# A change to a kernel

A Trainium2 kernel in raw Bass. Each change is traced through the code before it is run; then its result is given, and at the end why.

## The inputs

From the reference program:

~~~python
D_MODEL = 1024
BATCH = 1
SEQ = 256
DEPTH = 2
N_META = 16
BLOCK = 128
PAD = BLOCK - N_META
MLA_HEADS = 8
MLA_NOPE = 64
MLA_ROPE = 32
MLA_QK = MLA_NOPE + MLA_ROPE
MLA_V = 64
Q_LORA = 384
KV_LORA = 256
ROPE_BASE = 10000.0
FOX_HEADS = 8
FOX_DIM = 64
CONV_WIDTH = 3
D_FF = 4 * D_MODEL
EPS = 1e-6
NEG = -1e30
N_EVEN = (DEPTH + 1) // 2
N_ODD = DEPTH // 2
ATTN_SPLITS = (Q_LORA, KV_LORA, MLA_ROPE, FOX_HEADS * FOX_DIM, FOX_HEADS * FOX_DIM, FOX_HEADS * FOX_DIM, FOX_HEADS)
ATTN_IN = Q_LORA + KV_LORA + MLA_ROPE + 3 * FOX_HEADS * FOX_DIM + FOX_HEADS
MIX_OUT = MLA_HEADS * MLA_V + FOX_HEADS * FOX_DIM
N_MIXERS = 2
N_ATTN_LAYERS = (DEPTH + 1) // 2
N_MLSTM_LAYERS = DEPTH // 2
DA_HEADS = 8
DA_HEAD_DIM = 64
DA_V_DIM = 2 * DA_HEAD_DIM
DA_PROJ = 3 * DA_HEADS * 2 * DA_HEAD_DIM
Q_BLOCK = 128
REL_BUCKETS = 32
REL_MAX_DIST = 128
ML_HEADS = 4
ML_V_DIM = D_MODEL // ML_HEADS
ML_QK_DIM = ML_V_DIM // 2
ML_CHUNK = 64
CONV_WIDTH_2 = 4
D_FF_2 = 4 * D_MODEL
def setup_inputs(seed=0):
    out = dict(first_inputs(seed))
    for name, value in second_inputs(seed + 1).items():
        if name != "x":
            out[name + "_2"] = value
    return out
def setup_inputs(seed=0):
    import zlib
    import numpy as np
    out = dict(_drawn_inputs(seed))
    spreads = {}
    factors = {'g_mix': 3.331,
     'g_mlp': 3.057,
     'g_cq': 8.0,
     'g_ckv': 8.0,
     'g_q_mla': 8.0,
     'g_k_mla': 8.0,
     'g_q_fox': 8.0,
     'g_k_fox': 8.0,
     'b_forget': 64.0,
     'attn_lambda_q1_2': 200.0,
     'attn_lambda_k1_2': 3.395,
     'attn_lambda_q2_2': 23.208,
     'mlstm_norm_2': 13.216,
     'mlstm_b_i_2': 200.0,
     'mlstm_conv_b_2': 200.0,
     'mlstm_head_norm_2': 128.321,
     'rel_bias_2': 4.664,
     'attn_norm_2': 8.0,
     'attn_lambda_k2_2': 8.0,
     'attn_subln_2': 8.0,
     'mlp_norm_2': 8.0,
     'mlstm_conv_w_2': 4.613}
    for name, (base, spread) in spreads.items():
        noise = np.random.default_rng([zlib.crc32(name.encode()), seed]).standard_normal(out[name].shape)
        drawn = base * np.exp(spread * noise) if base else spread * noise
        out[name] = __import__('jax').numpy.asarray(drawn.astype(out[name].dtype))
    for name, factor in factors.items():
        out[name] = (out[name] * factor).astype(out[name].dtype)
    return out
~~~

## The kernel

This version passes the check below. Parts that the changes do not touch are left out, as marked.

~~~python
from contextlib import ExitStack
import concourse.bass as bass
from concourse import mybir
F32 = mybir.dt.float32
F32R = mybir.dt.float32r
ALU = mybir.AluOpType
ACT = mybir.ActivationFunctionType
P = 128
D = 1024
KB = D // P
N_META, SEQ = 16, 256
T = N_META + SEQ
HALO = N_META - 2
# ... lines 14 to 17 left out
NEG = -1e30
# ... lines 19 to 21 left out
HEADS = 8
NOPE, ROPE, QK, DV = 64, 32, 96, 64
Q_LORA, KV_LORA = 384, 256
CQB, CKVB = Q_LORA // P, KV_LORA // P
FOX = 64
# ... lines 27 to 29 left out
S = SEQ
TS = S // P
BUCKETS = 32
# ... lines 33 to 36 left out
RAW = 4
# ... lines 38 to 50 left out
def shape_constants():
    import numpy as np
    f = np.float32
    pos = np.arange(T, dtype=f)
    freq = f(10000.0) ** (-np.arange(0, ROPE, 2, dtype=f) / f(ROPE))
    ang = (pos[:, None] * freq[None, :]).astype(f)
    cos, sin = np.cos(ang).T.astype(f), np.sin(ang).T.astype(f)
    mask = np.zeros((TQ, NT * TQ), f)
    mask[:, (NT - 1) * TQ:][np.triu_indices(TQ, 1)] = NEG
    dist = 2 * P - 1 - np.arange(3 * P - 1)
    onehot = np.zeros((BUCKETS + 1, 3 * P), f)
    for x, d in enumerate(dist):
        onehot[t5_bucket(np.array([d]))[0] if d >= 0 else BUCKETS, x] = 1.0
    return {
        "c_ident": np.eye(P, dtype=f),
        "c_cos": np.concatenate([cos, cos]),
        "c_sin": np.concatenate([-sin, sin]),
        "c_mask": mask,
        "c_onehot": onehot,
    }
# ... lines 71 to 105 left out
VEC_A = [("g_mix", 16, P), ("g_mlp", 16, P), ("g_cq", CQB, P), ("g_ckv", CKVB, P), ("conv_w", 24, P),
         ("g_q_mla", 1, QK), ("g_k_mla", 1, QK), ("g_q_fox", 1, FOX), ("g_k_fox", 1, FOX), ("b_forget", 1, HEADS)]
VEC_B = [("attn_norm_2", 8, P), ("attn_subln_2", 1, P), ("mlstm_norm_2", 8, P), ("mlstm_conv_w_2", 32, P),
# ... lines 109 to 111 left out
    at, n = {}, 0
    for name, r, _ in vecs:
        at[name] = n
        n += r
    return at, n
def build(nc, d, out):
    blocks, base = plan()
    n_blocks = len(blocks)
    B = {k: v[0] for k, v in base.items()}
    G = {k: v[1] for k, v in base.items()}
# ... lines 122 to 131 left out
    row_a, na = rows_of(VEC_A)
    row_b, nb = rows_of(VEC_B)
    FULL, HALOED, LAST = (0, T), (HALO, T - HALO), (N_META, S)
# ... lines 135 to 140 left out
    with ExitStack() as ctx:
        D_KEYS = 6
        HALF, O_ACT = D // 2, 384
        def sb(name, shape, dt=F32, at=ctx):
            return at.enter_context(nc.sbuf_tensor(name, shape, dt))
        def sem(name):
            return ctx.enter_context(nc.semaphore(name))
        PS = ctx.enter_context(nc.psum_tensor("PS", [P, 8, 512], F32))
        raw = [sb(f"raw{i}", [P, 2 * D]) for i in range(RAW)]
# ... lines 150 to 160 stand in the diff
        act_r, act_s = sb("act_r", [P, 2, T]), sb("act_s", [P, 2, T])
        tmp = sb("tmp", [P, 2, T])
# ... lines 163 to 167 left out
        with ExitStack() as s:
            hid2 = sb("hid2", [P, FB * 2 * (T - HALO)], F32R, s)
            hh, hl = (hid2, 0), (hid2, 1)
            h_tok, o_gain, o_sq = sb("h_tok", [P, TS, D], F32, s), sb("o_gain", [P, D], F32, s), sb("o_sq", [P, HALF], F32, s)
            o_tok, o_out = h[:, 0:TS * D].rearrange("p (a d) -> p a d", a=TS), h_tok
# ... lines 173 to 180 stand in the diff
            az = sb("az", [P, N_Z, NT * TQ], F32, s)
            asq, ars = sb("asq", [P, 4, T], F32, s), sb("ars", [P, 4, T], F32, s)
# ... lines 183 to 206 left out
        with ExitStack() as s:
            mz = sb("mz", [P, 2 * KB * S], F32, s)
            mqk, mt1 = sb("mqk", [P, KB * S], F32, s), sb("mt1", [P, KB * S], F32, s)
            mvt = sb("mvt", [P, TS, D], F32, s)
# ... lines 211 to 213 left out
            m_cut = sb("m_cut", [P, S], F32, s)
            m_e, m_p = sb("m_e", [P, 2, TS, S], F32, s), sb("m_p", [P, 2, TS, S], F32, s)
# ... lines 216 to 223 stand in the diff
            a_s a_max a_exp a_t a_pt a_o a_half a_on a_ot cc_w0 cc_acc cc_y
            d_rt d_rtok d_zero d_hi d_lo d_s d_max d_exp d_ratio d_first d_prob d_t d_pt d_o d_osq d_ss d_ln d_rs d_res lam_dot lam_exp lam_done
            ms_done mg_zero m_scaled mq_first mq_conv mq_conv_odd mq_odd_step mq_log mq_arg mq_exp mq_done ms_log ms_arg mg_abs mg_ln mg_rows mg_t mg_u
            m_arg m_w m_causal m_s m_pr m_nd m_abs m_dmax m_rden m_hn m_hsq m_ss m_ln m_rs m_out""".split()
        Z = {n: sem(n) for n in names}
        w_hi, w_lo, w_used, psum_read = Z["w_hi"], Z["w_lo"], Z["w_used"], Z["psum_read"]
        block = ctx.enter_context(nc.Block())
        def std(ap):
            return ap.rearrange("p (k c) -> p k c", k=KB)
        def raw_view(b):
            kind, g, j = blocks[b]
            r = raw[g % RAW]
            if kind == "std":
                return std(r[:, :])[:, :, j * P:(j + 1) * P]
            if kind == "flog":
                return std(r[:, 0:KB * HEADS])
            if kind == "gate":
                return r[:, 0:KB * 2 * ML_HEADS].rearrange("p (k a c) -> p k a c", k=KB, a=2)
            if kind == "half":
                return r[:, :].rearrange("p (k c) -> p k c", k=KB // 2)[:, :, j * 2 * P:(j + 1) * 2 * P]
            if kind == "tok":
                return std(r[:, :])[:, j * (KB // 2):(j + 1) * (KB // 2), :]
            if kind == "row":
                return r[:, j * D:(j + 1) * D].rearrange("p (k c) -> p k c", k=2)
            return r[:, 0:(CQB if kind == "uq" else CKVB) * 2 * P]
        def part_view(buf, b):
            kind = blocks[b][0]
            r = buf[b % RING]
            if kind == "std":
                return std(r[:, :])
            if kind == "flog":
                return std(r[:, :])[:, :, 0:HEADS]
            if kind == "gate":
                return std(r[:, :])[:, :, 0:64].rearrange("p k (a c) -> p k a c", a=2)[:, :, :, 0:ML_HEADS]
            if kind in ("half", "tok"):
                return r[:, :].rearrange("p (k c) -> p k c", k=KB // 2)
            if kind == "row":
                return r[:, :].rearrange("p (k c) -> p k c", k=2)
            return r[:, 0:(CQB if kind == "uq" else CKVB) * 2 * P]
        def half_view(view, half):
            n = view.shape[1] // 2
            return view[:, half * n:half * n + n]
        def at(buf, n, tok):
            if isinstance(buf, tuple):
                return buf[0][:, bass.ds(n * (2 * T) + (buf[1] + tok[0]), tok[1])]
            return buf[:, bass.ds(n * T + tok[0], tok[1])]
# ... lines 270 to 287 left out
        def gain(n, k):
            which, col = GAIN[n]
            return (vec_a if which == "a" else vec_b)[:, bass.ds(k + col, 1)]
# ... lines 291 to 294 left out
        def f32(ap):
            return ap.bitcast(F32)
        def kpn(w):
            return w.rearrange("(k p) n -> p k n", p=P)
# ... lines 299 to 302 left out
        def a_bank(o):
# ... lines 304 to 311 stand in the diff
        M_TAIL = 3
# ... lines 313 to 322 left out
        V_LAST = (6, 12, 16, 20)
        ROW_AT = (10, 13, 16, 19)
        S_AT = (11, 14, 17, 20)
        D_AT = (13, 16, 19, 22)
# ... lines 327 to 333 stand in the diff
        LATENT = {13: 4, 15: 2, 16: 3, 17: 0, 18: 1}
# ... lines 335 to 342 left out
        D_V_AT = (17, 19, 21, 23)
# ... lines 344 to 369 left out
        def a_tile(n):
            hd, i = n // NT, n % NT
            t0, rows = tiles96()[i]
            return hd, i, t0, rows, t0 + rows
        @block.sync
        def _(sp):
            def load(g, src, i=0, width=2 * P, kbs=KB):
                if g >= RAW:
                    sp.wait_ge(w_lo, i + (last_block[g - RAW] + 1))
                dst = raw[g % RAW][:, 0:kbs * width].rearrange("p (k c) -> p k c", k=kbs)
                sp.dma_start(dst, src).then_inc(raw_ready[g % RAW], 16)
            def linear(stage, w, cols):
                for n, c in enumerate(cols):
                    load(G[stage] + n, kpn(w)[:, :, c:c + 2 * P])
            def mlp(m):
                with sp.Fori(0, FB // 8) as i:
                    for jj in range(4):
                        load(G[f"up{m}"] + jj, kpn(UPW[m])[:, :, bass.ds(i * D + jj * 2 * P, 2 * P)], i * 8)
                if m == 3:
                    for g in range(16):
                        rows = slice(g % 8 * HALF, (g % 8 + 1) * HALF)
                        load(G["dn3"] + g, kpn(DNW[m][rows, :])[:, :, o_cols(g // 8)], width=4 * P, kbs=4)
                    return
                with sp.Fori(0, 2) as i:
                    for jj in range(8):
                        ng, kc = jj // 4, jj % 4
# ... lines 396 to 407 stand in the diff
                load(G[f"a_uq{p}"], kpn(d["w_uq"][0])[:, :, p * 2 * P:(p + 1) * 2 * P], kbs=CQB)
                load(G[f"a_ukv{p}"], kpn(d["w_ukv"][0])[:, :, p * 2 * P:(p + 1) * 2 * P], kbs=CKVB)
            for stage, rows in (("a_of", slice(KB // 2, KB)), ("a_om", slice(0, KB // 2))):
                for n in range(2):
                    load(G[stage] + n, kpn(d["w_out_attn"][0])[:, rows, n * 4 * P:(n + 1) * 4 * P], width=4 * P, kbs=KB // 2)
            mlp(0)
            linear("c_in", d["w_in_conv"][0], [*range(D, 3 * D, 2 * P), *range(0, D, 2 * P)])
            linear("c_out", d["w_out_conv"][0], range(0, D, 2 * P))
# ... lines 416 to 427 left out
            for a in range(TS):
                sp.wait_ge(Z["out_right"], a + 1)
                sp.dma_start(out[0, a * P:(a + 1) * P, O_ACT:D], o_out[:, a, O_ACT:D]).then_inc(Z["out_sent"], 16)
            sp.wait_ge(Z["out_sent"], 2 * 16 * TS)
        @block.scalar
        def _(act):
            A = nc.scalar.activation
            def split_hi(b, i=0, per=8):
                if b >= n_blocks:
                    return
                g = blocks[b][1]
                act.wait_ge(raw_ready[g % RAW], i * (16 * (per // 2 // RAW)) + 16 * (g // RAW + 1))
                if b >= RING:
                    act.wait_ge(w_used, i * per + (b - RING + 1))
                A(part_view(whi, b), raw_view(b), ACT.Copy).then_inc(w_hi, 1)
# ... lines 443 to 481 left out
            def mlp(m, tok):
                up, dn, c0 = f"up{m}", f"dn{m}", FB * m
                def up_blocks(i):
                    for j in range(8):
                        if m:
# ... lines 487 to 489 left out
                            A(act_r[:, j % 2, 0:S], tmp[:, j % 2, 0:S], ACT.Relu).then_inc(Z["relu_done"], 1)
                            act.wait_ge(Z["relu_done"], i * 8 + (c0 - FB + j + 1))
                        else:
                            act.wait_ge(w_used, i * 8 + (B[up] + j + 1))
# ... lines 494 to 510 left out
                with act.Fori(0, 2) as i:
                    for j in range(16):
                        if j < 15:
                            split_hi(B[dn] + j + RING, i, 16)
                        if j % 8 >= 6:
                            o = 2 * (j // 8) + j % 8 - 6
                            residual(2 * m + 2, o, tok, (Z["h_ready"], 8 * m + o + 1), i)
                    split_hi(B[dn] + 15 + RING, i, 16)
            def out_square(c, a):
                act.wait_ge(Z["out_y"], TS * c + a + 1)
                if 2 * c + a:
# ... lines 522 to 563 stand in the diff
            norm(0, FULL)
            def fox_square(u):
# ... lines 566 to 569 left out
            def mla_square(v):
                rows = QK if v % 4 < 2 else NOPE
                if v % 2:
                    act.wait_ge(w_used, B["a_uq0"] + v // 2 + 1)
                else:
                    act.wait_ge(Z["a_half"], v // 2 + 1)
                A(asq[0:rows, v % 4, :], PS[0:rows, a_bank(O["a_uk"] + v), 0:T], ACT.Square).then_inc(Z["hsq_ready"], 1)
            def head_rstd(u):
# ... lines 578 to 581 left out
                A(ars[:, u % 4, :], PS[:, MISC, 0:T], ACT.Ln, bias=eps[:, 0:1] if fox else 0.0,
                  scale=1.0 / FOX if fox else 1.0 / QK).then_inc(Z["hln"], 1)
                act.wait_ge(Z["hln"], u + 1)
                A(ars[:, u % 4, :], ars[:, u % 4, :], ACT.Exp, scale=-0.5).then_inc(Z["hrs"], 1)
# ... lines 586 to 589 left out
            def a_exp(n):
                hd, i, t0, rows, w = a_tile(n)
# ... lines 592 to 594 left out
                A(a_e[0:rows, n % 3, 0:w], a_sm[0:rows, n % 2, 0:w], ACT.Exp, bias=a_st[0:rows, 1, n:n + 1], scale=-1.0,
                  accum_out=a_st[0:rows, 2, n:n + 1]).then_inc(Z["a_exp"], 1)
            for j in range(A_LEAD):
                if 6 <= j:
                    head_rstd(j - 6)
# ... lines 600 to 606 stand in the diff
                if j in (8, 10):
                    a_values((j - 8) // 2)
                if j == 5:
                    act.wait_ge(Z["fg_abs"], 1)
                    A(fgate[:, 2, :], fgate[:, 1, :], ACT.Exp, scale=-1.0).then_inc(Z["fg_ln"], 1)
                    act.wait_ge(Z["fg_ln"], 1)
                    A(fgate[:, 2, :], fgate[:, 2, :], ACT.Ln, bias=1.0).then_inc(Z["fg_ln"], 1)
                if j == 7:
                    act.wait_ge(Z["fg_rows"], 2)
                    act.wait_ge(Z["pool_set"], 2)
                    act.dma_start(aq[FOX + 1:FOX + 2, :, :], fgate[:, 3, :]).then_inc(Z["fg_sent"], 16)
                    act.dma_start(ak[FOX:FOX + 1, :, :], fgate[:, 2, :]).then_inc(Z["fg_sent"], 16)
            for n in range(-1, N_A + 3):
# ... lines 620 to 624 left out
                if n >= 8 and (n - 8) % (2 * NT) == 0:
                    p = (n - 8) // (2 * NT)
                    act.wait_ge(Z["a_ot"], p + 1)
                    A(at(yh, (p + 4) % 8, FULL), PS[:, SIDE, 0:T], ACT.Copy).then_inc(Z["y_hi"], 1)
# ... lines 629 to 665 left out
            act.dma_start(rel_many, bass.AP(rel_dram.tensor, 0, [[0, P], [1, HEADS * 3 * P]])).then_inc(Z["rel_spread"], 16)
# ... lines 667 to 782 left out
            def m_read_values(hd):
# ... lines 784 to 786 left out
                for a in range(TS):
                    A(mvt[:, a, hd * ML_V:(hd + 1) * ML_V], PS[:, bank("m_in", V_LAST[hd] - 1 + a), 0:ML_V], ACT.Copy,
                      scale=m_rt[:, a:a + 1]).then_inc(Z["m_vread"], 1)
# ... lines 790 to 840 left out
                    act.dma_start(m_row[:, 0, :, :], bass.AP(row_dram.tensor, 0, [[0, P], [S, 2], [1, S]])).then_inc(Z["row_in"], 16)
# ... lines 842 to 893 left out
            act.dma_start(o_gain[:, :], bass.AP(d["v_rows_b"].tensor, row_b["final_norm_2"] * P, [[0, P], [1, D]]))\
# ... lines 895 to 909 left out
        def _(dve):
# ... lines 911 to 918 left out
            def stt(o, a, s, b, op0, op1):
                return V.scalar_tensor_tensor(out=o, in0=a, scalar=s, in1=b, op0=op0, op1=op1)
# ... lines 921 to 932 left out
            def split_lo(b, i=0, per=8):
                if b >= n_blocks:
                    return
                dve.wait_ge(w_hi, i * per + (b + 1))
                V.tensor_tensor(part_view(wlo, b), raw_view(b), f32(part_view(whi, b)), ALU.subtract).then_inc(w_lo, 1)
# ... lines 938 to 943 left out
            def low_part(n, k, tok, i=0):
                kk = i * 4 + k
                dve.wait_ge(Z["x_hi"], i * 4 + (8 * n + k + 1))
                stt(at(xl, kk, tok), at(h, kk, tok), gain(n, kk), f32(at(xh, kk, tok)), ALU.mult, ALU.subtract)\
                    .then_inc(Z["x_ready"], 1)
# ... lines 949 to 957 left out
                        V.tensor_tensor(tmp[:, j % 2, 0:S], PS[:, b, 0:S], at(h, j, tok), ALU.add).then_inc(Z["out_half"], 1)
# ... lines 959 to 965 left out
            def mlp(m, tok):
# ... lines 967 to 1011 left out
                with dve.Fori(0, 2) as i:
                    for j in range(16):
                        o = 2 * (j // 8) + j % 8 - 6
                        if j % 8 >= 6:
                            dve.wait_ge(w_used, i * 16 + (B[dn] + j + 1))
                            t = tmp[:, o % 2, 0:tok[1]]
                            if m:
                                halves(t, bank(dn, o)).then_inc(psum_read, 1)
                                dve.wait_ge(psum_read, i * 4 + (O[dn] + o + 1))
                                mul(t, t, rstd2[:, 0:S]).then_inc(Z["dn_scaled"], 1)
                                dve.wait_ge(Z["dn_scaled"], i * 4 + (KB * (m - 1) + o + 1))
# ... lines 1023 to 1025 left out
                            V.tensor_tensor(at(h, i * 4 + o, tok), tmp[:, o % 2, 0:tok[1]], at(h, i * 4 + o, tok), ALU.add)\
                                .then_inc(Z["h_ready"], 1)
# ... lines 1028 to 1040 left out
            def out_tile(c, a):
                if c == 0:
                    dve.wait_ge(w_used, B["dn3"] + 16)
                else:
                    dve.wait_ge(Z["out_sum"], a + 1)
                stt(o_tok[:, a, o_cols(c)], PS[:, o_bank(c, a), :], o_st[:, 0, a:a + 1], h_tok[:, a, o_cols(c)], ALU.mult, ALU.add)\
                    .then_inc(Z["out_y"], 1)
            def out_gained(c, a):
                dve.wait_ge(Z["out_y"], TS * c + a + 1)
                mul(o_out[:, a, o_cols(c)], o_tok[:, a, o_cols(c)], o_gain[:, o_cols(c)]).then_inc(Z["out_g"], 1)
# ... lines 1051 to 1096 stand in the diff
            step(V.tensor_scalar(gqs[:, 1:2], va("g_q_mla"), float(QK) ** -0.5, None, ALU.mult))
            def fox_norm(u):
# ... lines 1099 to 1101 left out
                for e in range(2):
                    half = slice(FOX * e, FOX * e + FOX)
                    ins = stt((aq, ak)[k][0:FOX, 2 * a + e, :], z[half, 0:T], gqs[half, 2 * k:2 * k + 1], ars[half, u % 4, :],
# ... lines 1105 to 1127 left out
            def latent_low(j):
# ... lines 1129 to 1131 left out
                stt(at(cl, c, FULL), a_z(z_in(j))[:, 0:T], g, f32(at(ch, c, FULL)), ALU.mult, ALU.subtract).then_inc(Z["c_lo"], 1)
            def a_read(j):
                bk = a_bank(j)
                dve.wait_ge(w_used, B["a_in"] + j + 1)
                if j in (13, 15):
                    dve.wait_ge(Z["vt_t"], (j - 11) // 2)
                elif j >= 9 and j != 14:
                    dve.wait_ge(Z["hnorm"], j - 8 if j < A_LEAD else j - 11)
# ... lines 1140 to 1145 left out
            def a_max(n):
                hd, i, t0, rows, w = a_tile(n)
# ... lines 1148 to 1150 left out
                V.tensor_tensor_reduce(out=a_sm[0:rows, n % 2, 0:w], in0=PS[0:rows, 2 + n % 2, 0:w],
                                       in1=amask[0:rows, (NT - 1) * TQ - t0:(NT - 1) * TQ - t0 + w], scale=-1.0, scalar=-3 * NEG,
                                       op0=ALU.add, op1=ALU.min, accum_out=a_st[0:rows, 1, n:n + 1]).then_inc(Z["a_max"], 1)
            for j in range(A_LEAD):
                if j == A_LEAD - 1:
# ... lines 1156 to 1162 stand in the diff
                    step(V.tensor_scalar(fgate[:, 0, :], fgate[:, 0, :], va("b_forget", 0, 0, HEADS), None, ALU.add))
                    stt(fgate[:, 1, :], fgate[:, 0, :], -1.0, fgate[:, 0, :], ALU.mult, ALU.max).then_inc(Z["fg_abs"], 1)
                if j == 6:
                    dve.wait_ge(Z["fg_ln"], 2)
                    step(stt(fgate[:, 1, :], fgate[:, 0, :], 0.0, fgate[:, 2, :], ALU.min, ALU.subtract))
# ... lines 1168 to 1173 left out
                if j == 10:
                    dve.wait_ge(Z["mask_in"], 48)
                    dve.wait_ge(Z["pool_set"], 10)
                    V.tensor_scalar(gq[:, :], rope[:, :], gqs[:, 1:2], None, ALU.mult)
                    V.tensor_scalar(gkv[0:NOPE, :], rope[0:NOPE, :], va("g_k_mla", 0, 0, NOPE), None, ALU.mult).then_inc(Z["gq_set"], 1)
            def a_turn(n):
                hd, i, t0, rows, w = a_tile(n)
# ... lines 1181 to 1532 left out
                    V.tensor_copy(m_rt[:, :], PS[:, MISC, 0:TS]).then_inc(Z["m_rtok"], 1)
# ... lines 1534 to 1581 left out
        def _(pool):
            Gp = nc.gpsimd
            def sums(n, count, loop=False):
                if n >= 1:
                    pool.wait_ge(Z["norm_mm"], n - 1 + 1)
                Gp.memset(acc[:, 0:count], 0.0).then_inc(Z["acc_ready"], 1)
                def add(k, i=0):
                    if n in (3, 5, 7) and k < KB - 1:
                        pool.wait_ge(w_used, B[("c_out", "d_out", "m_out")[n // 2 - 1]] + k + 2)
                        pool.wait_ge(Z["x_ready"], 8 * n + k + 1)
                    elif n in (2, 4, 6) and k < 3:
                        pool.wait_ge(w_used, i * 16 + (B[f"dn{n // 2 - 1}"] + (8, 15, 16)[k]))
                    pool.wait_ge(Z["sq_ready"], i * 4 + (8 * n + k + 1))
                    pool.wait_ge(Z["acc_ready"], i * 4 + (9 * n + k + 1))
                    Gp.tensor_tensor(acc[:, 0:count], acc[:, 0:count], sq[:, k % 2, 0:count], ALU.add).then_inc(Z["acc_ready"], 1)
# ... lines 1597 to 1603 left out
            def squares(m, count):
                up = f"up{m}"
                with pool.Fori(0, FB // 8) as i:
                    for j in range(8):
                        if m:
                            pool.wait_ge(Z["relu_done"], i * 8 + (FB * (m - 1) + j + 1))
# ... lines 1610 to 1612 left out
                        Gp.tensor_tensor(act_s[:, j % 2, 0:count], act_r[:, j % 2, 0:count], act_r[:, j % 2, 0:count], ALU.mult)\
                            .then_inc(Z["hid_sq"], 1)
# ... lines 1615 to 1625 stand in the diff
            Gp.memset(bd[:, :], 0.0).then_inc(Z["pool_set"], 1)
            for e in range(2):
                pool.wait_ge(Z["pool_set"], 3 + e)
                Gp.memset(bd[FOX * e:FOX * e + FOX, FOX * e:FOX * e + FOX], 1.0).then_inc(Z["pool_set"], 1)
            pool.wait_ge(Z["pool_set"], 5)
            Gp.memset(a_e[:, :, T:NT * TQ], 0.0).then_inc(Z["pool_set"], 1)
            pool.wait_ge(Z["pool_set"], 6)
            Gp.memset(az[:, :, T:NT * TQ], 0.0).then_inc(Z["pool_set"], 1)
            pool.wait_ge(Z["pool_set"], 7)
            Gp.memset(a_pT[:, :, :], 0.0).then_inc(Z["pool_set"], 1)
            pool.wait_ge(Z["pool_set"], 8)
            Gp.memset(a_st[:, :, :], 1.0).then_inc(Z["pool_set"], 1)
            pool.wait_ge(Z["pool_set"], 9)
            Gp.memset(rope[0:NOPE, :], 1.0).then_inc(Z["pool_set"], 1)
            pool.wait_ge(Z["pool_set"], 10)
# ... lines 1641 to 1646 left out
            for m in (1, 2, 3):
# ... lines 1648 to 1651 left out
                if m == 1:
                    pool.wait_ge(w_used, B["d_in"])
# ... lines 1654 to 1693 left out
        def _(pe):
            mm = nc.tensor.matmul
# ... lines 1696 to 1716 left out
            def linear(stage, j, xhi, xlo, tok, ready=None, i=0, o=None, pair=False):
                b = B[stage] + j
                o = j if o is None else o
                free_bank(stage, o, i)
                pe.wait_ge(w_lo, i + (b + 1))
                order = [k for k, _ in ready[1]] if ready else range(KB)
                for n, k in enumerate(order):
                    if ready:
                        pe.wait_ge(ready[0], ready[1][n][1])
                    if pair:
                        last = paired(b, k, at(xhi, k, tok), both(xhi, k, tok), PS[:, bank(stage, o), :], n == 0, n == KB - 1)
                    else:
                        last = product(b, k, std_cols, at(xhi, k, tok), at(xlo, k, tok), PS[:, bank(stage, o), 0:tok[1]],
                                       n == 0, n == KB - 1)
                last.then_inc(w_used, 1)
# ... lines 1732 to 1748 left out
            def norm(n, count, src=None):
# ... lines 1750 to 1755 left out
                mm(PS[:, MISC, 0:count], ones[:, :], acc[:, 0:count], start=True, stop=True).then_inc(Z["norm_mm"], 1)
# ... lines 1757 to 1765 left out
            def mlp(m, tok):
# ... lines 1767 to 1775 left out
                with pe.Fori(0, 2) as i:
                    for j in range(16):
# ... lines 1778 to 1781 left out
                        pe.wait_ge(w_lo, i * 16 + (b + 1))
                        pe.wait_ge(Z["hid_ready"], 2 + FB * m + KB * (kc + 1))
                        for k in range(KB):
                            kk = kc * KB + k
                            if m:
                                last = paired(b, k, hid(hh, kk, S), both_hid(kk, S), PS[:, bank(dn, o), :], kk == 0, kk == FB - 1)
                            else:
# ... lines 1789 to 1816 stand in the diff
                elif o >= back:
                    pe.wait_ge(psum_read, o - back + 1)
            def a_block(j, ks):
                b = B["a_in"] + j
                if ks[0] == 0:
                    a_free(j)
                    pe.wait_ge(w_lo, b + 1)
                for k in ks:
                    last = product(b, k, std_cols, at(xh, k, FULL), at(xl, k, FULL), PS[:, a_bank(j), 0:T], k == 0, k == KB - 1)
                if ks[-1] == KB - 1:
                    last.then_inc(w_used, 1)
            def a_up(v):
# ... lines 1829 to 1831 left out
                pe.wait_ge(w_lo, b + 1)
# ... lines 1833 to 1836 left out
                last.then_inc(w_used if v % 2 else Z["a_half"], 1)
            def a_part(stage, q, ks):
                o, b = O[stage] + q, B[stage] + q // 2
                if ks[0] == 0:
                    a_free(o)
                    pe.wait_ge(w_lo, b + 1)
# ... lines 1843 to 1847 left out
                if ks[-1] == 3:
                    last.then_inc(w_used if q % 2 else Z["a_half"], 1)
            def head_sums(u):
# ... lines 1851 to 1858 left out
                rows = P if u < HEADS else QK + 1 if u % 4 < 2 else NOPE + 1
# ... lines 1860 to 1888 left out
            def a_scores(n):
                hd, i, t0, rows, w = a_tile(n)
# ... lines 1891 to 1900 left out
            def a_transpose(n):
                hd, i, t0, rows, w = a_tile(n)
# ... lines 1903 to 1909 left out
            def a_output(n):
                hd, i, t0, rows, w = a_tile(n)
# ... lines 1912 to 1921 left out
            def a_join(p):
# ... lines 1923 to 1926 left out
                    pe.wait_ge(Z["y_ready"], p)
# ... lines 1928 to 1939 stand in the diff
                        last = product(B["a_in"] + j, k, std_cols, at(xh, k, FULL), at(xl, k, FULL), PS[:, a_bank(j), 0:T],
                                       k == 0, k == KB - 1)
                    if some[-1] == KB - 1:
                        last.then_inc(w_used, 1)
            for j in range(2, A_LEAD):
                if j == A_LEAD - 1:
# ... lines 1946 to 1955 stand in the diff
                    head_sums(j - 5)
                if j in (7, 9):
                    a_values((j - 7) // 2)
            for n in range(N_A + 2):
# ... lines 1960 to 1969 left out
                if n == 5:
                    pe.wait_ge(Z["c_sq"], 2)
                    pe.wait_ge(Z["hln"], HEADS)
                    mm(PS[:, MISC, 0:T], ones[NOPE:QK, :], kpe[NOPE:QK, 2, :], start=True, stop=True).then_inc(Z["c_sum"], 1)
# ... lines 1974 to 2008 left out
            def d_values_in(j):
                b = B["d_in"] + j
                half = 0 if j + 1 in D_V_AT else 1
                pe.wait_ge(w_lo, b + 1)
                for a in range(TS):
                    rows = (N_META + a * P, P)
# ... lines 2015 to 2128 left out
            def m_values_in(j):
                b = B["m_in"] + j
                half = int(j in V_LAST)
                pe.wait_ge(w_lo, b + 1)
                for a in range(TS):
                    rows = (N_META + a * P, P)
# ... lines 2135 to 2236 left out
            for c in range(2):
                whole = 16 if c == 0 else 16 - RING
                for j in range(whole):
                    for a in range(TS):
                        last = out_block(c, j, a)
                    last.then_inc(w_used, 1)
                    if c == 0 and j == 4:
                        pe.wait_ge(w_lo, B["dn3"] + RING + 1)
                        pe.wait_ge(Z["norm_read"], 8)
# ... lines 2246 to 2253 left out
def kernel(**inputs):
# ... lines 2255 to 2258 left out
    turned = _np.r_[NOPE + ROPE // 2:QK, NOPE:NOPE + ROPE // 2]
    def rows(vecs):
        table = []
        for name, r, w in vecs:
            part = _np.zeros((r, P), _np.float32)
            part[:, 0:w] = _np.asarray(inputs[name]).reshape(r, w)
            if name == "g_q_mla":
# ... lines 2266 to 2274 stand in the diff
    data["w_uq"] = _np.concatenate([w_uq, w_uq[..., turned]], axis=-1).reshape(1, Q_LORA, HEADS * P)
    nc = _bacc.Bacc("TRN2", target_bir_lowering=False, num_devices=1)
    arrays, aps = {}, {}
    for name, value in data.items():
        a = _np.ascontiguousarray(value)
# ... lines 2280 to 2285 left out
~~~

## The check

Each version is built for the chip and then run in the instruction-level simulator with its race detector on. The run must end, and the outputs must be finite and agree with the reference within bounds. A version can fail by a data race, a semaphore race, a deadlock, NaN or inf, wrong values, a read of memory that it has not written, or a refusal by the build. The simulator fills memory that was never written with NaN and refuses most reads of bytes that still belong to an earlier tile.

## Change 1, to the kernel above

~~~diff
--- before.py
+++ after.py
@@ -150,11 +150,11 @@
         whi = [sb(f"whi{i}", [P, D], F32R) for i in range(RING)]
         wlo = [sb(f"wlo{i}", [P, D], F32R) for i in range(RING)]
         h = sb("h", [P, KB * T])
+        h_parts = h[:, :].rearrange("p (k t) -> p k t", k=KB)
         x2, y2 = sb("x2", [P, KB * 2 * T], F32R), sb("y2", [P, KB * 2 * T], F32R)
         xh, xl, yh, yl = (x2, 0), (x2, T), (y2, 0), (y2, T)
-        ident, ones = sb("ident", [P, P]), sb("ones", [P, P])
-        vrow_a, vrow_b = sb("vrow_a", [na, P]), sb("vrow_b", [nb, P])
-        vec_a, vec_b = sb("vec_a", [P, na]), sb("vec_b", [P, nb])
+        ones, vecs = sb("ones", [P, P]), sb("vecs", [P, P + na + nb])
+        ident, vec_a, vec_b = vecs[:, 0:P], vecs[:, P:P + na], vecs[:, P + na:P + na + nb]
         eps = sb("eps", [P, 2])
         lnv, rstd, rstd2 = sb("lnv", [P, T]), sb("rstd", [P, T]), sb("rstd2", [P, T])
         sq, acc = sb("sq", [P, 2, T]), sb("acc", [P, T])
@@ -173,8 +173,8 @@
             o_sums, o_st = sb("o_sums", [P, TS, 2], F32, s), sb("o_st", [P, 6, TS], F32, s)
         N_Z = 8
         with ExitStack() as s:
-            x_tok, meta_tok = sb("x_tok", [P, TS, D], F32, s), sb("meta_tok", [N_META, D], F32, s)
-            onehot, rel = sb("onehot", [BUCKETS + 1, 3 * P], F32, s), sb("rel", [BUCKETS + 1, HEADS], F32, s)
+            rel_in = sb("rel_in", [BUCKETS + 1, HEADS + 3 * P], F32, s)
+            rel, onehot = rel_in[:, 0:HEADS], rel_in[:, HEADS:HEADS + 3 * P]
             lam_in, lam_tmp = sb("lam_in", [P, 4, DV], F32, s), sb("lam_tmp", [P, 2, DV], F32, s)
         with ExitStack() as s:
             aq, ak = sb("aq", [P, HEADS, T], F32, s), sb("ak", [P, HEADS, T], F32, s)
@@ -216,8 +216,8 @@
             m_h, m_sq = sb("m_h", [P, 2, 2, S], F32, s), sb("m_sq", [P, 2, S], F32, s)
             m_d, m_rs = sb("m_d", [P, 2, S], F32, s), sb("m_rs", [P, 2, S], F32, s)
         raw_ready = [sem(f"raw_ready{i}") for i in range(RAW)]
-        names = """w_hi w_lo w_used psum_read const_in vec_in x_in lam_in_s x_right rel_in rel_mm rel_read rel_out mask_in rel_spread bias_in m_rt_mm m_rtok m_vread row_out row_in rows_in
-            relu_done dn_scaled out_half cs_ready const_set pool_set pro_t pro_ev h_ready x_hi x_ready sq_ready acc_ready norm_mm norm_ln norm_read rstd_ready
+        names = """w_hi w_lo w_used psum_read const_in x_in lam_in_s x_right w_half w_first w_first_lo rel_in rel_mm rel_read rel_out mask_in rel_spread bias_in m_rt_mm m_rtok m_vread row_out row_in rows_in
+            relu_done dn_scaled out_half cs_ready const_set pool_set h_ready x_hi x_ready sq_ready acc_ready norm_mm norm_ln norm_read rstd_ready
             y_hi y_ready hid_hi hid_sq hid_ready dve_step out_gain_in out_rt out_r2 out_tr out_sum out_y out_g out_sq out_base out_ln out_u out_rs out_left out_right out_sent
             c_hi c_lo c_sq c_sum c_row c_ln gq_set fg_abs fg_ln fg_rows fg_sent
             hsq_ready hss hln hrs hnorm vt_t vt_ev
@@ -304,8 +304,6 @@
             if o in (4, 5):
                 return o + 2
             return (o + 1) % PSR if o < A_LEAD or o >= O["a_om"] else (o + 1) % 2
-        def x_bank(k):
-            return (k + 1) % 8
         N_A = 2 * HEADS * NT
         N_D = HEADS * TS
         M_BLOCKS = 3 * KB + 1
@@ -327,7 +325,6 @@
         G_AT = (16, 20)
         L_AT = (13, 14, 17, 19, 21)
         og = mz[:, KB * S:2 * KB * S]
-        N_PRO = 2
         A_LEAD = 13
         T_BANK, A_O_BANK, SIDE = 5, 6, 7
         FOX_J = (0, 1, 2, 3, 7, 8, 9, 10)
@@ -396,12 +393,15 @@
                         w = kpn(DNW[m][kc * D:(kc + 1) * D, :])
                         load(G[f"dn{m}"] + jj, w[:, :, bass.ds(i * (4 * P) + ng * 2 * P, 2 * P)], i * 16)
             wa = d["w_in_attn"][0]
-            x_rows = d["x"][0].rearrange("(a p) n -> p a n", p=P)
-            sp.dma_start(x_tok[:, :, 0:HALF], x_rows[:, :, 0:HALF]).then_inc(Z["x_in"], 16)
-            sp.dma_start(x_tok[:, :, HALF:D], x_rows[:, :, HALF:D]).then_inc(Z["x_right"], 16)
+            for n in range(2):
+                ks = slice(n * KB // 2, (n + 1) * KB // 2)
+                sp.dma_start(h_parts[:, ks, :], d["h_in"][:, ks, :]).then_inc(Z[("x_in", "x_right")[n]], 16)
             half = HEADS * FOX // 2
             fq, fk, fv = (COL_FQ + n * HEADS * FOX for n in range(3))
-            linear("a_in", wa, [fq, fk])
+            for n in range(2):
+                ks = slice(n * KB // 2, (n + 1) * KB // 2)
+                sp.dma_start(std(raw[0][:, :])[:, ks, :], kpn(wa)[:, ks, fq:fq + 2 * P]).then_inc(raw_ready[0] if n else Z["w_half"], 16)
+            load(G["a_in"] + 1, kpn(wa)[:, :, fk:fk + 2 * P])
             load(G["a_flog"], kpn(wa)[:, :, COL_FLOG:COL_FLOG + HEADS], width=HEADS)
             linear("a_rest", wa, [fv, fq + half, fk + half, fv + half, 4 * P, 2 * P, 0])
             for p in range(HEADS // 2):
@@ -522,42 +522,36 @@
                     act.wait_ge(Z["out_sq"], TS * c + a)
                 A(o_sq[:, :], o_tok[:, a, o_cols(c)], ACT.Square, accum_out=o_sums[:, a, c:c + 1]).then_inc(Z["out_sq"], 1)
             nc.scalar.preload_act_table_set("natural_log_exp_and_others")
-            act.dma_start(ident[:, :], d["c_ident"]).then_inc(Z["const_in"], 16)
-            act.dma_start(vrow_a[:, :], d["v_rows_a"]).then_inc(Z["vec_in"], 16)
-            act.dma_start(meta_tok[:, :], d["meta_tokens"]).then_inc(Z["x_in"], 16)
-            act.dma_start(vrow_b[:, :], d["v_rows_b"]).then_inc(Z["vec_in"], 16)
-            act.dma_start(onehot[:, :], d["c_onehot"]).then_inc(Z["rel_in"], 16)
-            act.dma_start(rel[0:BUCKETS, :], d["rel_bias_2"]).then_inc(Z["rel_in"], 16)
+            act.dma_start(vecs[:, :], d["vecs"]).then_inc(Z["const_in"], 16)
+            act.dma_start(rel_in[:, :], d["rel_in"]).then_inc(Z["rel_in"], 16)
             for n, name in enumerate(("attn_lambda_q1_2", "attn_lambda_k1_2", "attn_lambda_q2_2", "attn_lambda_k2_2")):
                 act.dma_start(lam_in[:, n, :], bass.AP(d[name].tensor, 0, [[0, P], [1, DV]])).then_inc(Z["lam_in_s"], 16)
             def x_high(k):
-                act.wait_ge(Z["pro_t"], N_PRO + k + 1)
-                A(at(xh, k, FULL), PS[:, x_bank(k), 0:T], ACT.Copy, scale=gain(0, k)).then_inc(Z["x_hi"], 1)
+                act.wait_ge(Z["x_in" if k < KB // 2 else "x_right"], 16)
+                A(at(xh, k, FULL), at(h, k, FULL), ACT.Copy, scale=gain(0, k)).then_inc(Z["x_hi"], 1)
             def x_square(k):
-                act.wait_ge(Z["pro_ev"], N_PRO + k + 1)
-                if k > 1:
-                    act.wait_ge(Z["acc_ready"], k)
+                act.wait_ge(Z["acc_ready"], max(k, 1))
                 A(sq[:, k % 2, 0:T], at(h, k, FULL), ACT.Square).then_inc(Z["sq_ready"], 1)
-            act.wait_ge(Z["pro_ev"], 1)
-            for k in range(KB // 2):
-                x_high(k)
-            split_hi(0)
-            split_hi(1)
-            for k in range(KB // 2, KB):
-                x_high(k)
-            split_hi(2)
-            for k in range(KB // 2):
+            def first_hi(b, half):
+                act.wait_ge(raw_ready[0] if half else Z["w_half"], 16)
+                A(half_view(part_view(whi, b), half), half_view(raw_view(b), half), ACT.Copy).then_inc(w_hi if half else Z["w_first"], 1)
+            act.wait_ge(Z["const_in"], 16)
+            for half in range(2):
+                for k in range(half * KB // 2, (half + 1) * KB // 2):
+                    x_high(k)
+                for b in range(2):
+                    first_hi(b, half)
+            for k in range(KB):
                 x_square(k)
-            split_hi(3)
-            for k in range(KB // 2, KB):
-                x_square(k)
-            for b in (4, 5):
+                if k in (1, 4):
+                    split_hi(2 + k // 4)
+            for b in range(4, 8):
                 split_hi(b)
             act.wait_ge(Z["lam_dot"], 2)
             A(lam[:, 2:4], lam[:, 0:2], ACT.Exp).then_inc(Z["lam_exp"], 1)
             act.wait_ge(Z["rel_read"], 1)
             act.dma_start(rel_dram, rel_rows).then_inc(Z["rel_out"], 16)
-            act.wait_ge(Z["pro_t"], N_PRO + KB)
+            act.wait_ge(Z["rel_mm"], 1)
             act.dma_start(amask[:, :], d["c_mask"]).then_inc(Z["mask_in"], 16)
             act.dma_start(rope[NOPE:QK, :], d["c_cos"]).then_inc(Z["mask_in"], 16)
             act.dma_start(rope[QK:P, :], d["c_sin"]).then_inc(Z["mask_in"], 16)
@@ -600,7 +594,7 @@
                 if j == A_LEAD - 1:
                     act.wait_ge(Z["pool_set"], 10)
                     a_exp(0)
-                if j >= 2:
+                if j >= 4:
                     split_hi(B["a_in"] + j + RING)
                 if j in FOX_J:
                     fox_square(FOX_J.index(j))
@@ -1051,46 +1045,32 @@
             V.memset(eps[:, 0:1], EPS).then_inc(Z["const_set"], 1)
             V.memset(eps[:, 1:2], 1e-37).then_inc(Z["const_set"], 1)
             V.memset(ones[:, :], 1.0).then_inc(Z["const_set"], 1)
-            V.memset(rel[BUCKETS:BUCKETS + 1, :], NEG).then_inc(Z["const_set"], 1)
-            dve.wait_ge(Z["const_set"], 4)
+            dve.wait_ge(Z["const_set"], 3)
             V.tensor_copy(wlo[RING - 1][:, 0:2 * P].rearrange("p (a c) -> p a c", a=2), ones[:, :].unsqueeze(1).broadcast_to((P, 2, P)))\
                 .then_inc(Z["const_set"], 1)
             for n in range(2):
                 V.memset(tmp[:, n, :], 0.0).then_inc(Z["hid_ready"], 1)
-            def x_low(k):
-                dve.wait_ge(Z["x_hi"], k + 1)
-                stt(at(xl, k, FULL), PS[:, x_bank(k), 0:T], gain(0, k), f32(at(xh, k, FULL)), ALU.mult, ALU.subtract)\
-                    .then_inc(Z["x_ready"], 1)
-            def x_copy(k):
-                dve.wait_ge(Z["x_hi"], k + 1)
-                V.tensor_copy(at(h, k, FULL), PS[:, x_bank(k), 0:T]).then_inc(Z["pro_ev"], 1)
-            dve.wait_ge(Z["pro_t"], 2)
-            V.tensor_copy(vec_a[:, :], PS[:, 0, 0:na]).then_inc(Z["pro_ev"], 1)
-            V.tensor_copy(vec_b[:, :], PS[:, 0, P:P + nb]).then_inc(Z["pro_ev"], 1)
-            dve.wait_ge(Z["pro_ev"], 1)
-            for k in range(KB // 2):
-                x_low(k)
-            x_copy(0)
-            split_lo(0)
-            x_copy(1)
-            split_lo(1)
-            for k in range(KB // 2, KB):
-                x_low(k)
-            x_copy(2)
+            def first_lo(b, half):
+                dve.wait_ge(w_hi if half else Z["w_first"], b + 1)
+                V.tensor_tensor(half_view(part_view(wlo, b), half), half_view(raw_view(b), half),
+                                f32(half_view(part_view(whi, b), half)), ALU.subtract).then_inc(w_lo if half else Z["w_first_lo"], 1)
+            for half in range(2):
+                for k in range(half * KB // 2, (half + 1) * KB // 2):
+                    low_part(0, k, FULL)
+                for b in range(2):
+                    first_lo(b, half)
             split_lo(2)
-            for k in range(3, KB):
-                x_copy(k)
-            for b in (3, 4, 5):
-                split_lo(b)
             dve.wait_ge(Z["rel_mm"], 1)
             V.tensor_scalar(rel_rows, PS[0:HEADS, 5, 0:3 * P], float(DV) ** 0.5, None, ALU.mult).then_inc(Z["rel_read"], 1)
+            split_lo(3)
             dve.wait_ge(Z["lam_in_s"], 64)
             for n in range(2):
                 V.tensor_tensor_reduce(out=lam_tmp[:, n, :], in0=lam_in[:, 2 * n, :], in1=lam_in[:, 2 * n + 1, :], scale=1.0,
                                        scalar=0.0, op0=ALU.mult, op1=ALU.add, accum_out=lam[:, n:n + 1]).then_inc(Z["lam_dot"], 1)
             dve.wait_ge(Z["lam_dot"], 2)
+            for b in range(4, 8):
+                split_lo(b)
             norm(0, FULL)
-            dve.wait_ge(Z["pro_t"], N_PRO + KB)
             for lo in (0, FOX):
                 V.tensor_scalar(gqs[lo:lo + FOX, 0:1], va("g_q_fox", 0, 0, FOX), float(FOX) ** -0.5, None, ALU.mult)
                 V.tensor_scalar(gqs[lo:lo + FOX, 2:3], va("g_k_fox", 0, 0, FOX), 1.0, None, ALU.mult)
@@ -1156,7 +1136,7 @@
                     dve.wait_ge(Z["pool_set"], 10)
                     a_max(0)
                 a_read(j)
-                if 2 <= j < A_LEAD - 1:
+                if 4 <= j < A_LEAD - 1:
                     split_lo(B["a_in"] + j + RING)
                 if j == 4:
                     dve.wait_ge(psum_read, O["a_in"] + 5)
@@ -1615,11 +1595,10 @@
             for n in range(2):
                 Gp.memset(act_s[:, n, :], 0.0).then_inc(Z["hid_sq"], 1)
             sums(0, T)
-            pool.wait_ge(Z["pro_t"], N_PRO + KB)
             pool.wait_ge(Z["acc_ready"], 9)
             pool.wait_ge(Z["rel_mm"], 1)
+            pool.wait_ge(Z["lam_dot"], 2)
             Gp.memset(aq[FOX:FOX + 2, :, :], 1.0).then_inc(Z["pool_set"], 1)
-            pool.wait_ge(Z["lam_dot"], 2)
             pool.wait_ge(Z["pool_set"], 1)
             Gp.memset(ak[FOX:FOX + 2, :, :], 1.0).then_inc(Z["pool_set"], 1)
             pool.wait_ge(Z["pool_set"], 2)
@@ -1789,28 +1768,15 @@
                                 last = product(b, k, std_cols, hid(hh, kk, tok[1]), hid(hl, kk, tok[1]),
                                                PS[:, bank(dn, o), 0:tok[1]], kk == 0, kk == FB - 1)
                         last.then_inc(w_used, 1)
-            pe.wait_ge(Z["const_set"], 5)
+            pe.wait_ge(Z["const_set"], 4)
             for _ in range(WARM):
                 mm(PS[:, 7, 0:2 * P], wlo[RING - 1][:, 0:P], wlo[RING - 1][:, 0:2 * P], start=True, stop=True)
             pe.wait_ge(Z["const_in"], 16)
-            pe.wait_ge(Z["vec_in"], 32)
-            nc.tensor.transpose(PS[:, 0, 0:na], vrow_a[:, :], ident[0:na, 0:na]).then_inc(Z["pro_t"], 1)
-            nc.tensor.transpose(PS[:, 0, P:P + nb], vrow_b[:, :], ident[0:nb, 0:nb]).then_inc(Z["pro_t"], 1)
-            pe.wait_ge(Z["x_in"], 32)
-            for k in range(KB):
-                cols = slice(k * P, (k + 1) * P)
-                if k == KB // 2:
-                    pe.wait_ge(Z["x_right"], 16)
-                if k == KB - 1:
-                    pe.wait_ge(Z["pro_ev"], N_PRO)
-                nc.tensor.transpose(PS[:, x_bank(k), 0:N_META], meta_tok[:, cols], ident[0:N_META, 0:N_META])
-                for a in range(TS):
-                    last = nc.tensor.transpose(PS[:, x_bank(k), N_META + a * P:N_META + (a + 1) * P], x_tok[:, a, cols], ident[:, :])
-                last.then_inc(Z["pro_t"], 1)
+            pe.wait_ge(Z["rel_in"], 16)
+            mm(PS[0:HEADS, 5, 0:3 * P], rel, onehot, start=True, stop=True).then_inc(Z["rel_mm"], 1)
             def a_free(o):
                 back = PSR if o < A_LEAD or o >= O["a_om"] + 4 else 2
                 if o < 6:
-                    pe.wait_ge(Z["pro_ev"], N_PRO + (1, 2, 3, 8, 6, 7)[o])
                     return
                 if 2 <= o - O["a_om"] < 4:
                     pe.wait_ge(Z["a_max"], N_A - 3 + o - O["a_om"])
@@ -1928,12 +1894,9 @@
                 for i, (t0, rows) in enumerate(tiles96()):
                     last = nc.tensor.transpose(PS[:, SIDE, t0:t0 + rows], otok[0:rows, p % 2, i, :], ident[0:rows, 0:rows])
                 last.then_inc(Z["a_ot"], 1)
-            for j in range(2):
-                a_free(j)
             for some in (range(KB // 2), range(KB // 2, KB)):
                 for j in range(2):
-                    if some[0] == 0:
-                        pe.wait_ge(w_lo, B["a_in"] + j + 1)
+                    pe.wait_ge(w_lo if some[0] else Z["w_first_lo"], j + 1)
                     for k in some:
                         if j == 0:
                             pe.wait_ge(Z["x_ready"], k + 1)
@@ -1946,10 +1909,6 @@
                     pe.wait_ge(Z["fg_sent"], 32)
                     a_scores(0)
                 a_block(j, range(KB))
-                if j == 2:
-                    pe.wait_ge(Z["pro_ev"], N_PRO + 5)
-                    pe.wait_ge(Z["rel_in"], 32)
-                    mm(PS[0:HEADS, 5, 0:3 * P], rel[:, :], onehot[:, :], start=True, stop=True).then_inc(Z["rel_mm"], 1)
                 if j == 3:
                     norm(0, T)
                 if j >= 5:
@@ -2266,9 +2225,15 @@
                 part[:, QK:P] = part[:, turned]
             table.append(part)
         return _np.concatenate(table)
-    data = {"v_rows_a": rows(VEC_A), "v_rows_b": rows(VEC_B), **shape_constants()}
-    for name in ("x", "meta_tokens", "w_in_attn", "w_uq", "w_ukv", "w_out_attn", "w_in_conv", "w_out_conv", "w_mlp_up",
-                 "w_mlp_down", "rel_bias_2", "attn_w_in_2", "attn_lambda_q1_2", "attn_lambda_k1_2", "attn_lambda_q2_2",
+    consts = shape_constants()
+    data = {"v_rows_b": rows(VEC_B), **{name: consts[name] for name in ("c_cos", "c_sin", "c_mask")}}
+    tokens = _np.concatenate([_np.asarray(inputs["meta_tokens"]), _np.asarray(inputs["x"])[0]])
+    data["h_in"] = tokens.reshape(T, KB, P).transpose(2, 1, 0)
+    data["vecs"] = _np.concatenate([consts["c_ident"], rows(VEC_A).T, rows(VEC_B).T], axis=1)
+    never = _np.full((1, HEADS), NEG, _np.float32)
+    data["rel_in"] = _np.concatenate([_np.concatenate([_np.asarray(inputs["rel_bias_2"]), never]), consts["c_onehot"]], axis=1)
+    for name in ("w_in_attn", "w_uq", "w_ukv", "w_out_attn", "w_in_conv", "w_out_conv", "w_mlp_up",
+                 "w_mlp_down", "attn_w_in_2", "attn_lambda_q1_2", "attn_lambda_k1_2", "attn_lambda_q2_2",
                  "attn_lambda_k2_2", "attn_w_out_2", "mlstm_w_in_2", "mlstm_w_out_2", "mlp_w1_2", "mlp_w2_2"):
         data[name] = inputs[name]
     w_uq = _np.asarray(inputs["w_uq"]).reshape(1, Q_LORA, HEADS, QK)
~~~

### Trace

1. The hunks in order.
- `h_parts` views `h`. `vecs` [128, 128+na+nb] replaces `ident`, the `vrow_*` pair and `vec_a/b`.
- `rel_in` [33, 392] replaces `rel` and `onehot`. `x_tok` and `meta_tok` go.
- Semaphores: `vec_in pro_t pro_ev` go; `w_half w_first w_first_lo` come.
- `x_bank` and `N_PRO` go.
- SP sends `h_in` in two halves and raw[0] in two halves.
- ACT: two constant loads, x_high/x_square from `h`, `first_hi`, splits 0..7 in the prologue, loop splits from j=4.
- DVE: `const_set` reaches 4, `first_lo`, `low_part`, splits 0..7, loop splits from j=4.
- Pool: the `lam_dot` wait moves above the `aq` memset.
- PE: transposes go, the rel matmul comes first in bank 5, `a_free` returns for o<6.
- Host: `h_in`, `vecs`, `rel_in` are built.

2. Host layout. `tokens` is [272, 1024]; `reshape(T, KB, P).transpose(2, 1, 0)` gives [128, 8, 272] with element (p,k,t) = tokens[t, k*128+p]. `at(h, k, FULL)` reads `h[:, k*T ...]`, matching `"p (k t)"`. The slices are 0..4 and 4..8, so all eight k are covered. `vecs` is 128 columns of identity, then `rows(VEC_A).T` [128, na], then VEC_B, matching the three views. `rel_in` is 33 rows: 32 bias rows plus the NEG row, 8+384 columns. That row replaces the removed memset. `v_rows_b` stays for the `final_norm_2` load.

3. raw[0] in halves. Do counts hold? `w_half` gets 16, `raw_ready[0]` gets 16. `first_hi(b, 0)` waits `w_half` 16 and reads k 0..3; `first_hi(b, 1)` waits `raw_ready[0]` 16 and reads k 4..7. A later use of raw[0] (g=4, blocks 7 and 8) waits `raw_ready[0]` 32, which is 16+16. The g=4 load waits `w_lo` >= 2. Those are the half-1 subtractions of blocks 0 and 1, later on the DVE queue than half 0. The Trainium skill's TensorE page calls this queue strict FIFO, and the kernel already lets a later increment cover an earlier one. ACT's reads are covered by `w_first` and `w_hi`.

4. First products. PE's first pass waits `w_first_lo` >= j+1 (1, 2) and `x_ready` 1..4. The second waits `w_lo` 1, 2 and `x_ready` 5..8. `w_first_lo` follows DVE's wait on `w_first`, so whi half 0 is ordered too. j=1 needs no `x_ready` wait since j=0 on the same queue took it. Banks are `a_bank(0)=1` and `a_bank(1)=2`, so the two open groups do not share a bank.

5. x path. ACT waits `const_in` 16, then `x_in` or `x_right`, and increments `x_hi`. DVE's `low_part(0, k)` waits `x_hi` >= k+1, so its reads of `h` and `vec_a` follow both DMAs. x_square(0) and (1) wait `acc_ready` 1, the Pool memset. x_square(4) waits 4, meaning adds 0..2 are done, so sq[0] from k=2 is free. x_square(7) waits 7, adds 0..5. No cycle: Pool needs only `sq_ready`.

6. Warm-up operand. The warm matmuls read `wlo[RING - 1]`. Old and new prologues (0..5 then j=2, 0..7 then j=4) both make RING 4, so this is wlo[3], overwritten by `split_lo(3)`. The old guard was `pro_t`. Does something replace it? `split_lo(3)` now comes after `dve.wait_ge(Z["rel_mm"], 1)`, and `rel_mm` is incremented by a PE matmul behind the warm ones; matmuls complete in program order. Closed. Splits 0, 1, 2 touch other slots.

7. Can the longer prologue lock? ACT `split_hi(7)` waits `w_used` 4. PE's `a_block(3)` needs `w_lo` 4, from `split_lo(3)`, which needs `w_hi` 4 (ACT, at k=4), `rel_mm`, and nothing later. Next DVE waits `lam_in_s` 64, from DMAs issued at ACT's start. `split_lo(7)` waits `w_hi` 8. Block 7's g=4 load needs `w_lo` 2. PE then runs norm(0), whose sums come from Pool. `a_block(6)` waits for `psum_read` from DVE's `a_read`, after DVE norm, which depends on ACT's norm; ACT's waits on `lam_dot` 2 and `rel_read` 1 are both posted before DVE's splits 4..7. In the loop j=4 gives block 8 on both engines, ACT waiting `w_used` 5; no block is skipped or doubled.

8. Bank 5. The rel matmul writes PS[0:8, 5, 0:384], first use of the bank. DVE reads it before `split_lo(3)`. `a_block(3)` on PE waits `w_lo` 4, so norm(0) and everything later come after that read, whatever bank MISC is. Blocks 0..5 use 1, 2, 3, 0, 6, 7, each with no earlier reader, so the bare `return` loses no wait. Bank 7 had only PE's warm writes.

9. Overlay. The scope of `rel_in`, `lam_in`, `lam_tmp` holds 1568+1024+512 = 3104 bytes per partition at the base where `aq` (8704 bytes) starts. Pool's `aq` memset now waits `rel_mm` 1 and `lam_dot` 2. DVE's `aq` writes come after both of its own waits. `ak`, masks and `rope` lie beyond, so the lost `pro_t` waits protect nothing.

10. Constants. `const_set` is three memsets, a wait for 3, a copy, and PE waits 4. A hidden wait for 5 would hang, but the lines left out cannot be judged. The rel matmul takes [33, 8] and [33, 384] from partition 0, both fp32, legal. `gain` slices an AP with `bass.ds`, a form used on `kpn(...)` too.

11. Names. SBUF `rel_in` shares its name with a semaphore and a host array, `vecs` with a host array. `lam_in_s` carries a suffix beside `lam_in`. Whether the builder objects to a name shared with a host array is not shown; the Trainium skill does not say. It stays a residual risk.

12. Weighing. No printed line yields a race, wrong value or cycle. The riskiest access is `split_lo(3)` over the warm operand, closed by `dve.wait_ge(Z["rel_mm"], 1)`; next is `aq` over `lam_in`, closed by Pool's moved `lam_dot` wait. The forecast is a pass, with the build's view of repeated names as the main doubt.

Verdict before the run: it passes the check (chance of passing: 80 in 100).

### Result

The version passed the check. It also gave the right result on a Trainium2 chip.

## Why change 1 passed

A near version failed with a data race:

~~~text
RaceCondition: Single-core race (core 0)
WRITE(aq) without proper synchronization with prior op READ(lam_in) which is DVE instruction #22, but this WRITE is only synchronized with DVE instructions through #4.
Prior Instruction I-3855 : DVE TENSOR_TENSOR_REDUCE wait:S[lam_in_s]>=64 out=[dt.float32@lam_tmp_set:[[128, 128], [1, 64]], dt.float32@lam_set:[[12, 128], [1, 1]]] in=[dt.float32@lam_in_set:[[256, 128], [1, 64]], dt.float32@lam_in_set+64:[[256, 128], [1, 64]], 0, 1] isa_opcode=174 verify=True op_name=TENSOR_TENSOR_REDUCE rd1_en=True subdim=0 shape=CustomDveShape.TTSS imm2=0.0 row=1 perf_max=0 stateful=False 
[cut]
~~~

From that version to this one:

~~~diff
--- before.py
+++ after.py
@@ -1598,6 +1598,6 @@
             pool.wait_ge(Z["acc_ready"], 9)
             pool.wait_ge(Z["rel_mm"], 1)
+            pool.wait_ge(Z["lam_dot"], 2)
             Gp.memset(aq[FOX:FOX + 2, :, :], 1.0).then_inc(Z["pool_set"], 1)
-            pool.wait_ge(Z["lam_dot"], 2)
             pool.wait_ge(Z["pool_set"], 1)
             Gp.memset(ak[FOX:FOX + 2, :, :], 1.0).then_inc(Z["pool_set"], 1)
~~~

The weakest place is Pool's `Gp.memset(aq[FOX:FOX + 2, :, :], 1.0)`. Two `ExitStack` scopes overlay the same SBUF. The first now holds `rel_in` (1568 bytes per partition), `lam_in` (1024) and `lam_tmp` (512), 3104 bytes together. The next scope starts with `aq`, 8704 bytes, so `lam_in` lies wholly under it.

Before the change, `x_tok` and `meta_tok` took 12288 bytes first. That put `lam_in` under `ak`, and a `lam_dot` wait between the `aq` and `ak` memsets was enough. Removing the two buffers slides `lam_in` down, and the wait has to move with it. The line that holds is `pool.wait_ge(Z["lam_dot"], 2)` ahead of the `aq` memset; `rel_mm` 1 covers the matmul's reads of `rel` and `onehot`.

The near version kept the wait after that memset. Its message names WRITE(aq) against READ(lam_in) by DVE I-3855, synchronized only through DVE instruction #4, while the read is #22. The deciding rule comes from the code's scopes and the message: a write into reused bytes must be ordered after every earlier reader, here by a wait. The skill's overview page also calls unsynced concurrent access to the same memory a real hazard. The near version on a chip: not run.

The trace in hindsight. The forecast was right. Step 9 decided it: it placed `lam_in` under `aq` with 1568+1024+512 = 3104 bytes against 8704, and named Pool's moved `lam_dot` wait. Step 12 ranked `split_lo(3)` over the warm operand above this place, yet the near run failed at `aq`. The pass settles step 10's doubt about a hidden `const_set` wait for 5, and step 11's about names shared by buffers and host arrays. The bank numbers in steps 4 and 8 rested in part on `PSR`, whose definition is left out.

To carry over. When buffers are removed from an overlaid SBUF scope, recompute the offsets of those that remain and check that the first write to each buffer now above them waits for their last reader. A wait placed for the old layout can come one write too late.
